# A change to a kernel

A Trainium2 kernel in raw Bass. Each change is traced through the code before it is run; then its result is given, and at the end why.

## The inputs

From the reference program:

~~~python
D_MODEL = 1024
BATCH = 1
SEQ = 512
DEPTH = 2
CHUNK = 64
Q_BLOCK = 128
N_MIXERS = 2
N_A = (DEPTH + 1) // 2
N_B = DEPTH // 2
MLA_HEADS = 8
MLA_NOPE = 128
MLA_ROPE = 64
MLA_V = 128
MLA_Q_RANK = 384
MLA_KV_RANK = 256
MLA_IN = MLA_Q_RANK + MLA_KV_RANK + MLA_ROPE
ROPE_THETA = 10000.0
DIFF_HEADS = 8
DIFF_HEAD_DIM = 64
DIFF_V = 2 * DIFF_HEAD_DIM
DIFF_IN = 3 * DIFF_HEADS * 2 * DIFF_HEAD_DIM
D_FF = -(-8 * D_MODEL // (3 * 256)) * 256
ALPHA = (2 * DEPTH) ** 0.25
BETA = (8 * DEPTH) ** -0.25
LN_EPS = 1e-5
RMS_EPS = 1e-6
NEG_BIG = -1e30
N_EVEN = (DEPTH + 1) // 2
N_ODD = DEPTH // 2
D_A = D_MODEL // 2
A_CONV = 3
D_B = D_MODEL // 2
POOL_WINDOWS = (2, 4, 8, 16)
POOL_GROUPS = len(POOL_WINDOWS)
POOL_GC = D_B // POOL_GROUPS
EV_IN = 3 * D_A + D_B
EV_MIX = D_A + D_B
D_C = D_MODEL // 2
HEAD_DIM = 64
H_C = D_C // HEAD_DIM
D_D = D_MODEL // 2
D_CONV = 31
OD_IN = 3 * D_C + H_C + 2 * D_D
OD_MIX = D_C + D_D
D_FF_2 = int(math.ceil((8 * D_MODEL / 3) / 256) * 256)
def setup_inputs(seed=0):
    out = dict(first_inputs(seed))
    for name, value in second_inputs(seed + 1).items():
        if name != "x":
            out[name + "_2"] = value
    return out
def setup_inputs(seed=0):
    import zlib
    import numpy as np
    out = dict(_drawn_inputs(seed))
    spreads = {}
    factors = {'mla_g_q': 8.0,
     'mla_g_kv': 8.0,
     'diff_lam_k1': 8.0,
     'diff_lam_q2': 8.0,
     'diff_g_sub': 23.6,
     'od_forget_b_2': 39.016,
     'od_dw_b_2': 8.0,
     'od_cn_g_2': 6.058,
     'od_cn_b_2': 8.0,
     'ev_pool_scale_2': 3.378}
    for name, (base, spread) in spreads.items():
        noise = np.random.default_rng([zlib.crc32(name.encode()), seed]).standard_normal(out[name].shape)
        drawn = base * np.exp(spread * noise) if base else spread * noise
        out[name] = __import__('jax').numpy.asarray(drawn.astype(out[name].dtype))
    for name, factor in factors.items():
        out[name] = (out[name] * factor).astype(out[name].dtype)
    return out
~~~

## The kernel

This version passes the check below. Parts that the changes do not touch are left out, as marked.

~~~python
import itertools
import math
from contextlib import ExitStack
import concourse.bass as bass
import numpy as np
from concourse import mybir
F32 = mybir.dt.float32
F32R = mybir.dt.float32r
ALU = mybir.AluOpType
ACT = mybir.ActivationFunctionType
P = 128
S = 512
NB = S // P
D = 1024
KD = D // P
# ... lines 16 to 20 left out
HALF = 512
# ... lines 22 to 24 left out
GLU_BANKS = ((0, 1), (0, 1), (2, 0), (1, 2))
# ... lines 26 to 29 left out
TAPS = 31
CONV_BANK = (7, 4, 5, 3)
DIAGONALS = 4
COUNTS = (D // 2, QR, KVR, P)
WINDOWS = (2, 4, 8, 16)
PADC, PADW = TAPS - 1, 16
PADDING = (56, 136)
PCOL, _n = {}, 0
for _name, _w in (("g_c", 5), ("g_sub", 1), ("conv_w", 12), ("pool_s", 4),
                  ("dw_w", 4 * TAPS), ("dw_b", 4), ("cn_g", 4), ("cn_b", 4), ("lam", 4), ("f_b", 1)):
# ... lines 40 to 43 left out
for _name, _w in (("ident", P), ("dist", S), ("causal", P), ("invcnt", 64), ("slopes", 8)):
    CCOL[_name] = _n
    _n += _w
NCON = _n
RCOL = {"cos": 0, "sin": S, "mask": 2 * S}
OUT = (2048,) * 4
DOWN = ((4, 4, 4), (2, 4, 4))
# ... lines 51 to 59 stand in the diff
        if sizes is None:
            down = 0
            for half in range(2):
                for j in range(HID[half]):
                    units.append((name + "_gu", HID[0] * half + j, 2048))
                for n in DOWN[half] * 2:
                    units.append((name + "_dn", down, HALF * n))
# ... lines 67 to 74 left out
        off = PLACED.get((name, i))
# ... lines 76 to 107 left out
    def at(self, d=0):
        return self.n + d
    def add(self, k=1):
        self.n += k
def build(nc, x, xT, par, con, rcon, gb, w, out):
    ctx = ExitStack()
    with ctx:
        def sb(name, shape, dt=F32, stack=ctx):
            return stack.enter_context(nc.sbuf_tensor(name, shape, dt))
        def sem(name):
            return ctx.enter_context(nc.semaphore(name))
# ... lines 119 to 134 left out
        idle = ExitStack()
# ... lines 136 to 139 left out
        idle = ExitStack()
        fPT1 = sb("fPT1", [P, NB, S], F32, idle)
        idle.close()
        idle = ExitStack()
        mPT1 = sb("mPT1", [P, NB, S], F32, idle)
        idle.close()
        idle = ExitStack()
# ... lines 147 to 149 left out
        XH = sb("XH", [P, KD, S], F32R)
        XL = sb("XL", [P, KD, S], F32R)
# ... lines 152 to 162 left out
        ident = cons[:, CCOL["ident"]:CCOL["ident"] + P]
# ... lines 164 to 219 left out
        idle = ExitStack()
        ect = sb("ect", [P, NB, 2 * P], F32, idle)
        ezt = sb("ezt", [P, NB, 2 * P], F32, idle)
        idle.close()
# ... lines 224 to 226 left out
        eu = [sb(f"eu{i}", [P, PADW + S], F32, ph) for i in range(3)]
        ph.close()
        ph = ExitStack()
        lf_stack = ExitStack()
        lfz, lfa, lfe, lfu, lfl, lfs, lfc, lf0 = (sb(f"lf{n}", [8, S], F32, lf_stack) for n in "zaeulsc0")
# ... lines 232 to 237 stand in the diff
        fK = [sb(f"fK{i}", [P, S], F32, ph) for i in range(2)]
        fV = [sb(f"fV{i}", [P, NB, P], F32, ph) for i in range(2)]
        fVT = sb("fVT", [P, S], F32, ph)
        idle = ExitStack()
        fB1 = [sb(f"fB1{m}", [P, S], F32, idle) for m in range(2)]
        idle.close()
        dg = [sb(f"dg{i}", [P, 2 * P], F32R, ph) for i in range(DIAGONALS)]
        idle = ExitStack()
        fBD0 = sb("fBD0", [P, S], F32, idle)
        idle.close()
        cum = sb("cum", [8, S], F32, ph)
        fz = [sb(f"fz{i}", [P, PADC + S], F32, ph) for i in range(4)]
        idle = ExitStack()
        fYL = sb("fYL", [P, 2, S], F32R, idle)
        idle.close()
        fzH = sb("fzH", [P, PADC + S], F32R, ph)
        fzL = sb("fzL", [P, PADC + S], F32R, ph)
        cwH = sb("cwH", [P, TAPS], F32R, ph)
        cwL = sb("cwL", [P, TAPS], F32, ph)
# ... lines 257 to 263 left out
        bank = [ctx.enter_context(nc.psum_tensor(f"bank{i}", [P, S], F32)) for i in range(8)]
# ... lines 265 to 272 left out
        tile_done = sem("tile_done")
        tile_free = sem("tile_free")
        gate_done = sem("gate_done")
# ... lines 276 to 292 left out
        act_hi = sem("act_hi")
        act_lo = sem("act_lo")
# ... lines 295 to 298 left out
        xn_ready = sem("xn_ready")
# ... lines 300 to 304 left out
        var_ready = sem("var_ready")
        root_ready = sem("root_ready")
        latent_lo = sem("latent_lo")
        first_in = [sem(f"first_in{k}") for k in range(KD)]
        first_hi = sem("first_hi")
# ... lines 310 to 315 stand in the diff
        dg_used = sem("dg_used")
        conv_done = sem("conv_done")
        conv_kept = sem("conv_kept")
        to_rows = sem("to_rows")
# ... lines 320 to 340 left out
        def _(sp):
# ... lines 342 to 354 left out
            def load_norm(norm):
                sp.wait_ge(*((xn_ready, 8 * norm) if norm else (va_free, 16)))
# ... lines 357 to 361 left out
            norms = Count()
            for u in range(2, len(UNITS)):
                load(u)
                if u == FIRST_UNIT["mla_o"] + 2:
                    sp.wait_ge(w_used, FIRST_UNIT["mla_o"])
# ... lines 367 to 371 left out
            for t in range(NB):
                for d in range(2):
                    sp.wait_ge(xn_ready, 8 * 7 + 2 * t + d + 1)
                    sp.dma_start(out[t, :, d * HALF:(d + 1) * HALF], X[:, t, d * HALF:(d + 1) * HALF]).then_inc(stored, 16)
            sp.wait_ge(stored, 16 * 2 * NB)
        @block.scalar
        def _(act):
            unit, tiles, srcs, auxf, gates, small = (Count() for _ in range(6))
            def split_w(n=1):
                for _ in range(n):
                    name, i, size, off, overlaps = UNITS[unit.n]
                    arrivals = unit.n // SEMS + (1 if unit.n % SEMS else 0)
                    act.wait_ge(raw_ready[unit.n % SEMS], 16 * arrivals)
                    if overlaps >= 0:
                        act.wait_ge(w_used, overlaps + 1)
                    act.copy(whi[:, off:off + size], raw[:, off:off + size]).then_inc(hi_ready, 1)
                    unit.add()
            def split_x(dst, src):
                act.wait_ge(src_ready, srcs.at(1))
                act.copy(dst, src).then_inc(act_hi, 1)
                srcs.add()
            def split_at(dst, src, sem_, value):
                act.wait_ge(sem_, value)
                act.copy(dst, src).then_inc(act_hi, 1)
            halves = Count()
            earlies = Count()
            def layer_norm(banks, early):
                for t in range(NB):
                    if t == 3 and early:
                        split_w()
                    for d in range(2):
                        act.wait_ge(xt_done, halves.at(1))
                        act.copy(XH[:, 4 * d:4 * d + 4, t * P:(t + 1) * P],
                                 bank[banks[(2 * t + d) % 4]][:].rearrange("p (k q) -> p k q", q=P)).then_inc(xh_ready, 1)
                        halves.add()
            def ffn(last=False):
                split_w(2)
                for t in range(NB):
                    act.wait_ge(tile_done, tiles.at(t + 1))
                    act.activation(silt[:, t, :], bank[4 + t][:, 0:2 * P], ACT.Silu).then_inc(gate_done, 1)
                tiles.add(NB)
                gates.add(NB)
                for half in range(2):
                    n = HID[half]
                    for j in range(0 if half else 2, n):
                        split_w()
                        i = gates.n % 2
                        act.wait_ge(tile_done, tiles.at(1))
                        if gates.n >= 2:
                            act.wait_ge(tile_free, tiles.at(-2))
                        act.activation(sil[i][:], bank[2 * i][:], ACT.Silu).then_inc(gate_done, 1)
                        gates.add()
                        tiles.add(2)
                        act.wait_ge(tile_free, tiles.at())
                        act.copy(HH[:, j, :], hf[i][:]).then_inc(act_hi, 1)
                        if half == 0 and j == 2:
                            for e in range(2):
                                earlies.add()
                                act.wait_ge(et_done, earlies.at())
                                act.copy(HH[:, e, :], bank[4 + e][:]).then_inc(eh_ready, 1)
                    if half == 0:
                        split_w(6)
                    else:
                        split_w(4 if last else 5)
# ... lines 436 to 456 left out
            def exp_row(row, negcol, sumcol):
                rows_.add()
                act.wait_ge(lg_free, rows_.at())
                act.activation(row, row, ACT.Exp, bias=negcol, scale=-1.0, accum_out=sumcol).then_inc(exp_done, 1)
# ... lines 461 to 463 left out
            def scale_row(row, col):
                act.activation(row, row, ACT.Copy, scale=col).then_inc(p_ready, 1)
            def keep_p(pt, b, qb):
# ... lines 467 to 469 left out
                act.copy(pt[:, 0:qb + 1, qb * P:n], bank[b][:, 0:n].rearrange("p (k q) -> p k q", q=P)).then_inc(tr_free, 1)
            split_w()
            tiles.add(7)
            def mla_high(p):
                for m in range(2):
                    vax.add()
                    act.wait_ge(va_done, vax.at())
                    act.copy(XH[:, 2 * p + m, :], bank[6 + m][:]).then_inc(oh_ready, 1)
# ... lines 478 to 504 left out
            def distances(h):
                slope = CCOL["slopes"] + h
                act.activation(dB[h % 2][:], dist, ACT.Copy, scale=cons[:, slope:slope + 1]).then_inc(db_ready, 1)
            def high_head(h):
                vax.add()
                act.wait_ge(va_free, vax.at())
                act.copy(YH[:, h, :], dO[h % 2][:]).then_inc(act_hi, 1)
# ... lines 512 to 537 left out
            for t in range(NB):
                act.wait_ge(tile_done, tiles.at(t + 1))
                act.copy(ect[:, t, :], bank[t][:, 0:2 * P]).then_inc(ec_ready, 1)
            split_w(3)
            for j in range(4):
                split_x(EPH[:, j, :], EP[:, j, :])
            tiles.add(12)
            split_w(3)
            for j in range(4):
                split_at(EPH[:, j, :], EY[:, 4 + j, :], tile_free, tiles.at(j + 1))
            tiles.add(4)
            split_w(2)
            tiles.add(4)
            for j in range(4):
                split_at(EAH[:, j, :], EY[:, j, :], tile_free, tiles.at(j - 3))
# ... lines 553 to 572 stand in the diff
            small.add()
            act.wait_ge(small_act, small.at())
            act.activation(lfs[:], lfa[:], ACT.Sigmoid).then_inc(small_act, 1)
            small.add()
            act.activation(lfe[:], lfa[:], ACT.Exp, scale=-1.0).then_inc(small_act, 1)
            act.wait_ge(small_dve, 2)
# ... lines 579 to 591 stand in the diff
                    ins = act.activation(fC[:, i, :], bank[CONV_BANK[i]][:], ACT.Identity, bias=pcol("dw_b", i))
                else:
                    ins = act.copy(fC[:, i, :], bank[CONV_BANK[i]][:])
                ins.then_inc(conv_kept, 1)
            def keep_rows(t):
                act.wait_ge(to_rows, t + 1)
                act.copy(fz[t][:, 0:S], bank[3][:]).then_inc(rows_kept, 1)
            def keep_cols(c):
                act.wait_ge(to_cols, c + 1)
                act.copy(fC[:, c, :], bank[3][:]).then_inc(cols_kept, 1)
            def gate_biases(p):
# ... lines 603 to 611 stand in the diff
            act.wait_ge(rows_out, 16)
            gate_biases(0)
            diagonals(range(16, 20))
            sigmoid(2)
            diagonals(range(20, TAPS))
            keep_conv(1, conv_done, 1)
            keep_conv(0, dg_used, TAPS)
            split_w()
            sigmoid(3)
            split_w()
            keep_conv(2, conv_done, 2)
            tiles.add(3)
            def odd_high(k):
                vax.add()
                act.wait_ge(va_done, vax.at())
                act.copy((fYH if k < 2 else XH)[:, k, :], bank[6][:]).then_inc(oh_ready, 1)
            for s in range(17):
# ... lines 629 to 652 left out
                if s == 8:
                    act.wait_ge(cn_ready, 1)
                    for t in range(NB):
                        act.activation(fz[t][:, 0:S], fz[t][:, 0:S], ACT.Identity, bias=st[:, 3 * NB + t:3 * NB + t + 1],
                                       scale=root[:, t:t + 1]).then_inc(rows_scaled, 1)
                if s in (9, 10):
                    keep_cols((1, 3)[s - 9])
                if s == 11:
                    act.wait_ge(cols_kept, 4)
                    for c in range(4):
                        act.activation(fC[:, c, :], fC[:, c, :], ACT.Silu, bias=pcol("cn_b", c), scale=pcol("cn_g", c)).then_inc(swished, 1)
                if qb == 1 and p < 3 or s in (12, 14):
                    split_w()
                if s == 12:
                    act.wait_ge(tile_free, tiles.at())
# ... lines 668 to 677 left out
        def _(pool):
            unit, his, whis = Count(), Count(), Count()
            def split_w(n=1):
                for _ in range(n):
                    name, i, size, off, overlaps = UNITS[unit.n]
                    pool.wait_ge(hi_ready, whis.at(1))
                    pool.tensor_tensor(wlo[:, off:off + size], raw[:, off:off + size],
                                       whi[:, off:off + size].bitcast(F32), ALU.subtract).then_inc(lo_ready, 1)
                    unit.add()
                    whis.add()
# ... lines 688 to 691 left out
            def split_x(dst, src, hi):
                pool.wait_ge(act_hi, his.at(1))
                pool.tensor_tensor(dst, src, hi.bitcast(F32), ALU.subtract).then_inc(act_lo, 1)
                his.add()
            vars_, norms = Count(), Count()
# ... lines 697 to 700 left out
            def layer_norm():
                for t in range(NB):
                    norms.add()
                    pool.wait_ge(tvar_ready, norms.at())
                    pool.tensor_tensor(troot[:, t:t + 1], tvar[:, t:t + 1], neg_half[:, 0:1], ALU.pow).then_inc(troot_ready, 1)
            def ffn(last=False):
                pool.wait_ge(xn_ready, 2 * norms.n)
                split_w(3)
                for half in range(2):
                    for j in range(0 if half else 2, HID[half]):
                        split_w()
                        split_x(HL[:, j, :], hf[j % 2][:], HH[:, j, :])
                    if half == 0:
                        split_w(6)
                    else:
                        split_w(4 if last else 5)
# ... lines 717 to 740 left out
            pool.wait_ge(xn_ready, 2 * norms.n)
# ... lines 742 to 751 left out
            layer_norm()
            ffn()
            layer_norm()
            pool.wait_ge(xn_ready, 2 * norms.n)
            split_w(5)
            for j in range(4):
                split_x(EPL[:, j, :], EP[:, j, :], EPH[:, j, :])
            split_w(3)
            for j in range(4):
                split_x(EPL[:, j, :], EY[:, 4 + j, :], EPH[:, j, :])
            split_w(2)
            for j in range(4):
                split_x(EAL[:, j, :], EY[:, j, :], EAH[:, j, :])
            split_w(3)
# ... lines 766 to 774 stand in the diff
                    pool.tensor_tensor(fBD[p % 2][m], fB[p % 2][m][:].rearrange("p (k q) -> p k q", q=P),
                                       causal.unsqueeze(1).to_broadcast([P, NB, P]), ALU.add).then_inc(gate_ready, 1)
            diagonal_biases(0)
            split_w(2)
            diagonal_biases(1)
            split_w()
            diagonal_biases(2)
            split_w()
            inverse_root()
            diagonal_biases(3)
            split_w(2)
            for k in (4, 5, 6, 7):
                split_x(XL[:, k, :], fC[:, k - 4, :], XH[:, k, :])
            split_w()
            split_w(2)
            layer_norm()
            ffn(True)
            layer_norm()
        @block.tensor
        def _(pe):
            unit, tiles, los, aux, accs, norms, ins_, roots, probs, lgs, trs, vas = (Count() for _ in range(12))
            freed = {}
            used_up = [0]
            def begin_unit(retire=1):
                pe.wait_ge(lo_ready, unit.at(1))
                off = UNITS[unit.n][3]
                used_up[0] += retire if unit.n else 0
                unit.add()
                return off
# ... lines 804 to 807 left out
            def claim(b):
                if b in freed:
                    pe.wait_ge(*freed[b])
            def tile_end(ins, b):
                ins.then_inc(tile_done, 1)
                tiles.add()
                freed[b] = (tile_free, tiles.n)
            def product(out, off, xh, xl, start, stop):
                release(pe.matmul(out, whi[:, off:off + P], xh, start=start, stop=False))
                pe.matmul(out, whi[:, off:off + P], xl, start=False, stop=False)
                return pe.matmul(out, wlo[:, off:off + P], xh, start=False, stop=stop)
# ... lines 819 to 827 left out
            def opening(nt, ks=range(KD)):
                off = begin_unit() - ks[0] * nt * P
                def lhs(wt, k, t):
                    return wt[:, off + (k * nt + t) * P:off + (k * nt + t + 1) * P]
                for k in ks:
                    if k % 4 == 0:
                        pe.wait_ge(xh_ready, norms.at(k // 4 - 1))
                    for which in (whi, wlo):
                        for t in range(nt):
                            if k == 0 and which is whi:
                                claim(t)
                            release(pe.matmul(bank[t][:], lhs(which, k, t), XH[:, k, :], start=k == 0 and which is whi, stop=False))
                for k in ks:
                    if k % 4 == 0:
                        pe.wait_ge(xl_ready, norms.at(k // 4 - 1))
                    for t in range(nt):
                        ins = pe.matmul(bank[t][:], lhs(whi, k, t), XL[:, k, :], start=False, stop=k == KD - 1)
                        if k == KD - 1:
                            tile_end(ins, t)
            def unit_into(banks):
                off = begin_unit()
                for t, b in enumerate(banks):
                    tile(b, [off + (k * len(banks) + t) * P for k in range(KD)])
# ... lines 851 to 859 left out
            def first_steps(off, ks, source, first, depth, b0, early=0):
                for k in ks:
                    xh, xl = source(k)
                    if k >= early:
                        pe.wait_ge(act_lo, los.at(k + 1 - early))
# ... lines 865 to 891 left out
            def v_transposes(b, src, ready):
                pe.wait_ge(tile_free, ready)
# ... lines 894 to 957 left out
            def early_units(b0=4):
                def part(t, i, off):
                    rows, out, ks = slice(t * P, (t + 1) * P), bank[b0 + t][:], range(4 * i, 4 * i + 4)
                    pe.wait_ge(xh_ready, norms.at(2 * t + i + 1))
# ... lines 962 to 967 left out
                    pe.wait_ge(xl_ready, norms.at(2 * t + i + 1))
# ... lines 969 to 983 left out
            def early_transposes():
                pe.wait_ge(tile_free, tiles.at(-2))
# ... lines 986 to 993 left out
            def token_transposes(t):
                if norms.n == 14 * NB:
                    return
                for d in range(2):
                    b = tb0[0] + (2 * t + d) % 4
                    pe.wait_ge(xn_ready, norms.at(2 * t + d + 1))
# ... lines 1000 to 1037 left out
            def ffn(values=False):
                for half in range(2):
                    n, first = HID[half], 0 if half else 2
                    for j in range(first, n):
                        unit_tiles(2, 2 * (j % 2))
                        if half == 0 and j == 2:
                            early_transposes()
                    if first:
                        pe.wait_ge(early_lo, earlies.at())
                    ends = list(itertools.accumulate(DOWN[half], initial=0))
                    groups = [range(a, b) for a, b in zip(ends, ends[1:])]
                    for ks in groups:
                        first_steps(begin_unit(), ks, hidden, ks[0], n, 4, first)
                    los.add(n - first)
                    tb0[0] = 4
                    last_units(groups, hidden, n, 0, half == 1, values)
# ... lines 1054 to 1122 left out
            for s in range(16):
                p, qb = divmod(s, 4)
                i, n = p % 2, (qb + 1) * P
                if qb == 0:
                    pe.wait_ge(tile_free, tiles.at())
# ... lines 1128 to 1187 left out
            for s in range(32):
                h, j = divmod(s, 4)
                i, n = h % 2, (j + 1) * P
                if j == 0:
                    pe.wait_ge(tile_free, tiles.at(-1 if h in (2, 4, 6) else 0))
# ... lines 1193 to 1226 left out
            pe.wait_ge(tile_free, tiles.at(-1))
# ... lines 1228 to 1235 left out
            unit_into((6, 7))
            unit_into((4, 5))
            off = begin_unit()
            for i in range(4):
                pe.wait_ge(act_lo, los.at(i + 1))
                claim(i)
                tile_end(product(bank[i][:], off + i * P, EPH[:, i, :], EPL[:, i, :], True, True), i)
            los.add(4)
            unit_into((4, 5))
            unit_into((6, 7))
            def mixed(k):
                return (EPH[:, k, :], EPL[:, k, :]) if k < 4 else (EAH[:, k - 4, :], EAL[:, k - 4, :])
# ... lines 1248 to 1254 stand in the diff
                    d, z = dg[k % DIAGONALS], slice(k, k + S)
                    pe.matmul(bank[7][:], d[:, 0:P], fzH[:, z], start=k == 0, stop=False)
                    pe.matmul(bank[7][:], d[:, 0:P], fzL[:, z], start=False, stop=False)
                    pe.matmul(bank[7][:], d[:, P:2 * P], fzH[:, z], start=False, stop=k == TAPS - 1).then_inc(dg_used, 1)
            def rows_of(t):
                pe.wait_ge(conv_kept, 4)
                claim(3)
                for c in range(4):
                    ins = pe.transpose(bank[3][:, c * P:(c + 1) * P], fC[:, c, t * P:(t + 1) * P], ident)
                ins.then_inc(to_rows, 1)
                freed[3] = (rows_kept, t + 1)
            def cols_of(c):
                pe.wait_ge(rows_scaled, NB)
                claim(3)
                for t in range(NB):
                    ins = pe.transpose(bank[3][:, t * P:(t + 1) * P], fz[t][:, c * P:(c + 1) * P], ident)
                ins.then_inc(to_cols, 1)
                freed[3] = (cols_kept, c + 1)
            def odd_attend(p):
                pe.wait_ge(tr_free, trs.n)
                claim(6)
                for m in range(2):
                    half = slice(64 * m, 64 * m + 64)
# ... lines 1278 to 1288 stand in the diff
            conv_taps(range(16, TAPS))
            freed[3], freed[4], freed[5], freed[7] = ((conv_kept, n) for n in (4, 1, 3, 2))
            unit_into(GLU_BANKS[3])
            unit_into((0, 6, 7))
            out_ready = {k: (act_lo, los.at(k - 3)) for k in (4, 5, 6, 7)}
# ... lines 1294 to 1298 left out
            for s in range(16):
                p, qb = divmod(s, 4)
                i, n = p % 2, (qb + 1) * P
                if qb == 0:
                    pe.wait_ge(tile_free, tiles.at())
# ... lines 1304 to 1343 left out
        def _(dve):
            tiles, aux, los, steps, exps, gates, outs, roots, smalls, accs, norms, lgs, vas, recs, ohs = (Count() for _ in range(15))
# ... lines 1346 to 1350 left out
            def take(op, n=1):
                dve.wait_ge(tile_done, tiles.at(n))
                op().then_inc(tile_free, n)
                tiles.add(n)
# ... lines 1355 to 1383 left out
            def low_half(t, d, banks):
                dve.wait_ge(xh_ready, 8 * norms.n + 2 * t + d + 1)
                cols = slice(t * P, (t + 1) * P)
                dve.tensor_tensor(XL[:, 4 * d:4 * d + 4, cols], bank[banks[(2 * t + d) % 4]][:].rearrange("p (k q) -> p k q", q=P),
                                  XH[:, 4 * d:4 * d + 4, cols].bitcast(F32), ALU.subtract).then_inc(xl_ready, 1)
            def token_norm(b0, tbanks, scale):
# ... lines 1390 to 1393 left out
                for t in range(NB):
# ... lines 1395 to 1401 left out
                    if t == 0:
                        dve.wait_ge(gb_in, 16 * (norms.n + 1))
                    for d in range(2):
                        dve.scalar_tensor_tensor(xhalf(t, d), xhalf(t, d), moment[:, t, 0:1], GB[:, d * HALF:(d + 1) * HALF],
                                                 ALU.subtract, ALU.mult).then_inc(step, 1)
                        steps.add()
                    dve.wait_ge(troot_ready, 4 * norms.n + t + 1)
                    for d in range(2):
                        dve.wait_ge(step, steps.at(d - 1))
                        dve.scalar_tensor_tensor(xhalf(t, d), xhalf(t, d), troot[:, t:t + 1], GB[:, D + d * HALF:D + (d + 1) * HALF],
                                                 ALU.mult, ALU.add).then_inc(xn_ready, 1)
# ... lines 1413 to 1418 left out
            def ffn():
                for t in range(NB):
                    dve.wait_ge(gate_done, gates.at(t + 1))
                    take(lambda: dve.tensor_tensor(hft[:, t, :], silt[:, t, :], bank[4 + t][:, 2 * P:4 * P], ALU.mult))
                gates.add(NB)
                for half in range(2):
                    for j in range(0 if half else 2, HID[half]):
                        i = j % 2
                        dve.wait_ge(gate_done, gates.at(1))
                        if los.n > 1:
                            dve.wait_ge(act_lo, los.at(-1))
                        take(lambda: dve.tensor_tensor(hf[i][:], sil[i][:], bank[2 * i + 1][:], ALU.mult), 2)
                        gates.add()
                        los.add()
                        if half == 0 and j == 3:
                            for e in range(2):
                                earlies.add()
                                dve.wait_ge(eh_ready, earlies.at())
                                dve.tensor_tensor(HL[:, e, :], bank[4 + e][:], HH[:, e, :].bitcast(F32), ALU.subtract).then_inc(early_lo, 1)
                    if half == 0:
                        for d in range(2):
                            for t in range(NB):
                                add_half(t, d, (4, 0)[d] + t, ALPHA)
                        dve.wait_ge(acc_free, accs.at())
                    else:
                        token_norm(0, (4, 5, 6, 7), 1.0)
# ... lines 1445 to 1469 left out
            def normalise(A, i, qb, col):
# ... lines 1471 to 1475 left out
                dve.tensor_scalar(row, row, A["rinv"][:, col:col + 1], None, ALU.mult).then_inc(p_ready, 1)
# ... lines 1477 to 1482 left out
            for k in range(KD):
                dve.wait_ge(first_in[k], 32)
                link(dve.tensor_copy(XH[:, k, :], xs[:, k, :]))
                dve.tensor_tensor(XL[:, k, :], xs[:, k, :], XH[:, k, :].bitcast(F32), ALU.subtract).then_inc(x_split, 1)
            dve.wait_ge(raw_ready[1], 16)
            link(dve.tensor_copy(whi[:, 3072:6144], raw[:, 3072:6144]))
            dve.tensor_tensor(wlo[:, 3072:6144], raw[:, 3072:6144], whi[:, 3072:6144].bitcast(F32),
                              ALU.subtract).then_inc(dve_split, 1)
            dve.wait_ge(par_in, 48)
            dve.tensor_tensor(lam[:, 0:2], parm[:, PCOL["lam"]:PCOL["lam"] + 4:2], parm[:, PCOL["lam"] + 1:PCOL["lam"] + 4:2],
                              ALU.mult).then_inc(small_dve, 1)
            dve.tensor_scalar(gsub[:], pcol("g_sub"), 1.0 - LAMBDA_INIT, None, ALU.mult)
            cosT, sinT, maskT = (rtab[:, RCOL[n]:RCOL[n] + S] for n in ("cos", "sin", "mask"))
            def rope(dst, b):
                dve.wait_ge(tile_done, tiles.at(1))
                for q in range(4):
                    a, o = 32 * q, 32 * (q ^ 1)
                    dve.tensor_tensor(shift[o:o + 32, :], bank[b][a:a + 32, :], sinT[a:a + 32, :], ALU.mult).then_inc(step, 1)
# ... lines 1501 to 1503 left out
                dve.wait_ge(tile_free, tiles.at())
                dve.tensor_tensor(dst[:], dst[:], shift[:], ALU.add).then_inc(rope_ready, 1)
            def latent_tile(j, b, dst, begin, end):
                c = Cf[:, j, :]
                dve.wait_ge(tile_done, tiles.at(1))
                link(dve.tensor_copy(c, bank[b][:]))
                take(lambda: dve.tensor_tensor((dst if begin else sqt)[:], c, bank[b][:], ALU.mult))
                if not begin:
                    dve.wait_ge(tile_free, tiles.at())
# ... lines 1513 to 1521 left out
            def low_latents(js):
                for j in js:
                    dve.wait_ge(act_hi, (3, 4, 5, 1, 2)[j])
                    dve.tensor_tensor(CL[:, j, :], Cf[:, j, :], CH[:, j, :].bitcast(F32), ALU.subtract).then_inc(latent_lo, 1)
# ... lines 1526 to 1572 left out
            def weights_of_row(s, j):
# ... lines 1574 to 1578 left out
                dve.scalar_tensor_tensor(dL[i][0][:, 0:n], dL[i][1][:, 0:n], ratio[:, i:i + 1], dL[i][0][:, 0:n],
                                         ALU.mult, ALU.add).then_inc(p_ready, 1)
# ... lines 1581 to 1586 left out
            def head_value(h):
                o = dO[h % 2][:]
                if h > 1:
                    dve.wait_ge(act_lo, los.at(h - 1))
# ... lines 1591 to 1631 left out
            def pool_tile(i):
# ... lines 1633 to 1635 left out
                dve.wait_ge(tile_free, tiles.at())
# ... lines 1637 to 1643 left out
                dve.tensor_tensor(EP[:, i, 0:PADW], EP[:, i, 0:PADW], eu[0][:, PADW:2 * PADW], ALU.subtract).then_inc(src_ready, 1)
# ... lines 1645 to 1659 left out
            for i in (2, 3):
                b = (6, 4)[i - 2]
                copy_tile(ec[:], b)
                dve.wait_ge(tile_free, tiles.at())
                take(lambda: dve.tensor_tensor(ez[:, 2:2 + S], bank[b + 1][:], ec[:], ALU.mult))
                dve.wait_ge(tile_free, tiles.at())
                conv_tile(i)
            los.add(4)
            for i in range(4):
                take(lambda: dve.tensor_scalar(EY[:, 4 + i, :], bank[i][:], pcol("pool_s", i), None, ALU.mult))
            for i in range(4):
                take(lambda: dve.tensor_tensor(EY[:, i, :], bank[4 + i][:], EY[:, i, :], ALU.mult))
# ... lines 1672 to 1679 stand in the diff
                take(lambda: dve.tensor_tensor(fz[i][:, PADC:], fsig[:], bank[GLU_BANKS[i][0]][:], ALU.mult), 2)
                dve.wait_ge(tile_free, tiles.at())
            taps_left = [(i, k) for i in range(1, 4) for k in range(TAPS)]
            def taps(n):
                for _ in range(n):
                    i, k = taps_left.pop(0)
                    acc, wk = bank[CONV_BANK[i]][:], pcol("dw_w", 4 * k + i)
                    if k == 0:
                        ins = dve.tensor_scalar(acc, fz[i][:, 0:S], wk, pcol("dw_b", i), ALU.mult, ALU.add)
                    else:
                        ins = dve.scalar_tensor_tensor(acc, fz[i][:, k:k + S], wk, acc, ALU.mult, ALU.add)
                    if k < TAPS - 1:
# ... lines 1692 to 1702 stand in the diff
            dve.wait_ge(small_dve, 2)
            link(dve.scalar_tensor_tensor(lfc[:], lfu[:], 1.0, lfe[:], ALU.subtract, ALU.subtract))
            link(dve.scalar_tensor_tensor(lfc[:], lfc[:], -1.0 / HD_SCALE, lfs[:], ALU.mult, ALU.mult))
            smalls.add()
            dve.wait_ge(small_act, smalls.at())
# ... lines 1708 to 1715 stand in the diff
            def forget_logits(s, m, qb, col, b):
                n0 = qb * P
                out = fL[s % 2][m]
                dve.wait_ge(lg_done, lgs.at(1))
                lgs.add()
                first = BIG
                if qb:
                    first = partmax[:, col:col + 1]
                    link(dve.tensor_tensor_reduce(
                        out=out[:, 0:n0], in0=bank[b][:, 0:n0], in1=fB[s // 4 % 2][m][:, 0:n0], scale=-HD_SCALE, scalar=BIG,
                        op0=ALU.add, op1=ALU.min, accum_out=first))
                dve.tensor_tensor_reduce(
                    out=out[:, n0:n0 + P], in0=bank[b][:, n0:n0 + P], in1=fBD[s // 4 % 2][m][:, qb, :], scale=-HD_SCALE,
# ... lines 1729 to 1736 left out
            for s in range(17):
# ... lines 1738 to 1755 left out
                taps(min(5, len(taps_left)))
# ... lines 1757 to 1760 left out
                    row_stats(2)
                if s == 8:
                    row_stats(3)
                    dve.tensor_scalar(st[:, 2 * NB:3 * NB], moment[:, :, 1], LN_EPS, None, ALU.add).then_inc(var_ready, 1)
                    roots.add()
# ... lines 1766 to 1772 stand in the diff
    f = lambda a: np.asarray(a)
    def ktiles(m):
        return m.reshape(m.shape[0] // P, P, m.shape[1]).transpose(1, 0, 2)
    def unit(m, size=None):
        u = ktiles(m).reshape(P, -1)
        return u if size is None or u.shape[1] == size else np.pad(u, ((0, 0), (0, size - u.shape[1])))
    def down(m, depths):
        starts = np.cumsum((0,) + depths)
        units = [unit(m[a * P:b * P, d * HALF:(d + 1) * HALF], 4 * HALF) for d in range(2) for a, b in zip(starts, starts[1:])]
        return np.stack(units)
    w = {}
    win = f(inp["mla_w_in"])[0]
    kr = win[:, 640:704]
    w["mla_in"] = np.stack([unit(win[:, 0:384]), unit(np.concatenate([win[:, 384:640], kr, kr], 1))][::-1])
# ... lines 1787 to 1804 left out
    win = f(inp["diff_w_in"])[0].reshape(KD, P, 3, 8, P)
# ... lines 1806 to 1808 left out
    late = [late[h // 2, :, 4 * (h % 2):4 * (h % 2) + 4].reshape(P, 512) for h in range(6)] + [late[3].reshape(P, 1024)]
    w["diff_qk"] = qk[0:1]
    w["diff_in"] = np.stack([np.pad(np.concatenate([q, v], 1), ((0, 0), (0, 1024 - v.shape[1]))) for q, v in zip(qk[1:], late)])
    w["diff_o"] = down(f(inp["diff_w_o"])[0], (4, 4))
    win = f(inp["ev_w_in_2"])[0].reshape(KD, P, 4, 4, P)
    u, b = (win[:, :, i].reshape(KD, P, 2, 2, P).transpose(2, 1, 0, 3, 4).reshape(2, P, 2048) for i in (3, 0))
    cv = win[:, :, 1:3].transpose(3, 1, 0, 2, 4).reshape(4, P, 2048)
    pool = f(inp["ev_pool_w_2"])[0].transpose(1, 0, 2).reshape(P, 512)
    early = win[:, :, 1:3, 0:2].reshape(2, 4, P, HALF).transpose(0, 2, 1, 3).reshape(2, P, 2048)
    w["ev_in"] = np.concatenate([early, u, cv[2:]])
    w["ev_pool"], w["ev_b"] = pool[None], b
    m = f(inp["ev_w_out_2"])[0]
    w["ev_o"] = down(np.concatenate([m[D // 2:], m[:D // 2]]), (4, 4))
# ... lines 1822 to 1828 stand in the diff
    cols = lambda a: f(a).reshape(-1, P).T
    pad = lambda a: np.pad(f(a).reshape(-1, 1), ((0, P - f(a).size), (0, 0)))
    par = np.concatenate([
        cols(inp["mla_g_q"]), cols(inp["mla_g_kv"]), cols(inp["diff_g_sub"]), cols(inp["ev_conv_w_2"]),
        cols(inp["ev_pool_scale_2"]), cols(inp["od_dw_w_2"]), cols(inp["od_dw_b_2"]), cols(inp["od_cn_g_2"]),
# ... lines 1834 to 1836 left out
    norms = []
    for tag in ("", "_2"):
        for layer in range(2):
            for kind in ("ln_mix", "ln_ffn"):
                row = np.concatenate([f(inp[f"{kind}_g{tag}"])[layer], f(inp[f"{kind}_b{tag}"])[layer]])
# ... lines 1842 to 1851 left out
    for g, win in enumerate(WINDOWS):
# ... lines 1853 to 1875 left out
~~~

## The check

Each version is built for the chip and then run in the instruction-level simulator with its race detector on. The run must end, and the outputs must be finite and agree with the reference within bounds. A version can fail by a data race, a semaphore race, a deadlock, NaN or inf, wrong values, a read of memory that it has not written, or a refusal by the build. The simulator fills memory that was never written with NaN and refuses most reads of bytes that still belong to an earlier tile.

## Change 1, to the kernel above

~~~diff
--- before.py
+++ after.py
@@ -51,9 +51,9 @@
 STREAM = [("mla_in", (3072, 3072)), ("mla_pair", (2176,) * 4), ("mla_o", OUT), ("ffn0", None),
           ("diff_v", (2048,) * 2), ("diff_qk", (2048,)), ("diff_in", (2560,) * 6 + (3072,)), ("diff_o", OUT), ("ffn1", None),
           ("ev_in", (2048,) * 6), ("ev_pool", (512,)), ("ev_b", (2048,) * 2), ("ev_o", OUT), ("ffn2", None),
-          ("od_glu0", (2048,)), ("od_f", (1024,)), ("od_glu", (2048,) * 3), ("od_in", (3072,) * 4), ("od_o", OUT),
+          ("od_early", (2048,) * 2), ("od_f", (1024,)), ("od_glu", (2048,) * 2), ("od_in", (3072,) * 4), ("od_o", OUT),
           ("ffn3", None)]
-PLACED = {("mla_o", 1): 4096, ("od_f", 0): 4096}
+PLACED = {("mla_o", 1): 4096, ("od_f", 0): 4096, ("od_glu", 1): 4096}
 def unit_table():
     units = []
     for name, sizes in STREAM:
@@ -232,6 +232,10 @@
         lf_stack.close()
         fL = [[sb(f"fL{i}{m}", [P, S], F32, ph) for m in range(2)] for i in range(2)]
         fPT = [sb("fPT0", [P, NB, S], F32, ph), fPT1]
+        idle = ExitStack()
+        sgt = sb("sgt", [P, NB, 2 * P], F32, idle)
+        zt = sb("zt", [P, NB, 2 * P], F32, idle)
+        idle.close()
         fC = sb("fC", [P, 4, S], F32, ph)
         fYH = sb("fYH", [P, 2, S], F32R, ph)
         fQ = [sb(f"fQ{i}", [P, S], F32, ph) for i in range(2)]
@@ -310,6 +314,10 @@
         first_lo = sem("first_lo")
         x_split = sem("x_split")
         rope_ready = sem("rope_ready")
+        gz_done = sem("gz_done")
+        z_kept = sem("z_kept")
+        z_high = sem("z_high")
+        z_low = sem("z_low")
         cw_hi = sem("cw_hi")
         cw_lo = sem("cw_lo")
         dg_ready = sem("dg_ready")
@@ -553,20 +561,34 @@
             split_w(3)
             layer_norm((0, 1, 2, 3), True)
             ffn()
-            layer_norm((4, 5, 6, 7), False)
+            layer_norm((4, 5, 6, 7), True)
+            def diagonals(ks):
+                for k in ks:
+                    if k >= DIAGONALS:
+                        act.wait_ge(dg_used, k - DIAGONALS + 1)
+                    d = dg[k % DIAGONALS]
+                    act.activation(d[:, 0:P], ident, ACT.Copy, scale=cwH[:, k:k + 1].bitcast(F32))
+                    act.activation(d[:, P:2 * P], ident, ACT.Copy, scale=cwL[:, k:k + 1]).then_inc(dg_ready, 1)
             def sigmoid(i):
                 act.wait_ge(tile_done, tiles.at(2))
-                if i:
-                    act.wait_ge(tile_free, tiles.at())
+                act.wait_ge(tile_free, tiles.at())
                 act.activation(fsig[:], bank[GLU_BANKS[i][1]][:], ACT.Sigmoid).then_inc(gate_done, 1)
                 gates.add()
                 tiles.add(2)
-            split_w(2)
             act.copy(cwH[:], parm[:, PCOL["dw_w"]:PCOL["dw_w"] + 4 * TAPS:4]).then_inc(cw_hi, 1)
-            sigmoid(0)
-            act.wait_ge(tile_free, tiles.at())
-            act.copy(fzH[:], fz[0][:]).then_inc(act_hi, 1)
             split_w()
+            for t in range(NB):
+                act.wait_ge(tile_done, tiles.at(t + 1))
+                act.activation(sgt[:, t, :], bank[t][:, 2 * P:4 * P], ACT.Sigmoid).then_inc(gate_done, 1)
+            gates.add(NB)
+            tiles.add(NB)
+            split_w()
+            act.wait_ge(gz_done, 1)
+            act.copy(fz[1][:, PADC:], bank[5][:]).then_inc(z_kept, 1)
+            act.wait_ge(gz_done, 2)
+            act.copy(fzH[:, PADC:], bank[6][:]).then_inc(z_high, 1)
+            act.wait_ge(cw_lo, 1)
+            diagonals(range(0, 4))
             tiles.add(1)
             act.wait_ge(tile_free, tiles.at())
             act.activation(lfa[:], lfz[:], ACT.Abs).then_inc(small_act, 1)
@@ -579,13 +601,6 @@
             act.activation(lfl[:], lfu[:], ACT.Ln).then_inc(small_act, 1)
             small.add(2)
             split_w()
-            def diagonals(ks):
-                for k in ks:
-                    if k >= DIAGONALS:
-                        act.wait_ge(dg_used, k - DIAGONALS + 1)
-                    d = dg[k % DIAGONALS]
-                    act.activation(d[:, 0:P], ident, ACT.Copy, scale=cwH[:, k:k + 1].bitcast(F32))
-                    act.activation(d[:, P:2 * P], ident, ACT.Copy, scale=cwL[:, k:k + 1]).then_inc(dg_ready, 1)
             def keep_conv(i, sem_, value):
                 act.wait_ge(sem_, value)
                 if i == 0:
@@ -603,9 +618,6 @@
                 for m in range(2):
                     h = 2 * p + m
                     act.dma_start(fB[p % 2][m][:], gate_rows[h:h + 1, :].to_broadcast([P, S])).then_inc(gate_in[p % 2], 16)
-            act.wait_ge(cw_lo, 1)
-            diagonals(range(0, 4))
-            sigmoid(1)
             act.wait_ge(cum_ready, 1)
             act.dma_start(gate_rows, cum[:]).then_inc(rows_out, 16)
             diagonals(range(4, 16))
@@ -766,9 +778,8 @@
             layer_norm()
             ffn()
             layer_norm()
-            split_w(2)
-            split_x(fzL[:], fz[0][:], fzH[:])
-            split_w(2)
+            pool.wait_ge(xn_ready, 2 * norms.n)
+            split_w(4)
             def diagonal_biases(p):
                 pool.wait_ge(gate_in[p % 2], 32 * (p // 2 + 1))
                 for m in range(2):
@@ -1248,7 +1259,7 @@
             for ks in OUT_KS:
                 out_steps(begin_unit(), ks, mixed)
             out_units(mixed)
-            ffn()
+            ffn(True)
             def conv_taps(ks):
                 for k in ks:
                     pe.wait_ge(dg_ready, k + 1)
@@ -1278,11 +1289,22 @@
                     ins = attend(6, half, fV[p % 2], half, fPT[m])
                 value_end(ins, 6)
                 out_ready[p] = (va_free, vas.n)
-            opening(2)
-            unit_into((2,))
-            unit_into(GLU_BANKS[1])
-            pe.wait_ge(act_lo, los.at(1))
-            los.add()
+            def z_transposes():
+                for e, b in ((1, 5), (0, 6)):
+                    claim(b)
+                    for t in range(NB):
+                        ins = pe.transpose(bank[b][:, t * P:(t + 1) * P], zt[:, t, e * P:(e + 1) * P], ident)
+                    ins.then_inc(gz_done, 1)
+                freed[5], freed[6] = (z_kept, 1), (z_low, 1)
+            off, gated = begin_unit(), tiles.at()
+            claim(2)
+            for k in range(KD):
+                if k == 3:
+                    pe.wait_ge(tile_free, gated)
+                    z_transposes()
+                ins = product(bank[2][:], off + k * P, XH[:, k, :], XL[:, k, :], k == 0, k == KD - 1)
+            tile_end(ins, 2)
+            pe.wait_ge(z_low, 1)
             claim(7)
             conv_taps(range(0, 16))
             unit_into(GLU_BANKS[2])
@@ -1672,8 +1694,8 @@
             los.add(KD)
             out_projection()
             ffn()
-            for i in range(4):
-                dve.memset(fz[i][:, 0:PADC], 0.0)
+            for z in (fzH, fzL, *fz[1:]):
+                dve.memset(z[:, 0:PADC], 0.0)
             def glu(i):
                 dve.wait_ge(gate_done, gates.at(1))
                 gates.add()
@@ -1692,11 +1714,19 @@
                         link(ins)
                     else:
                         ins.then_inc(conv_done, 1)
-            glu(0)
             dve.wait_ge(cw_hi, 1)
             dve.tensor_tensor(cwL[:], parm[:, PCOL["dw_w"]:PCOL["dw_w"] + 4 * TAPS:4], cwH[:].bitcast(F32), ALU.subtract).then_inc(cw_lo, 1)
+            for t in range(NB):
+                dve.wait_ge(gate_done, gates.at(t + 1))
+                take(lambda: dve.tensor_tensor(zt[:, t, :], sgt[:, t, :], bank[t][:, 0:2 * P], ALU.mult))
+            gates.add(NB)
+            dve.wait_ge(z_high, 1)
+            dve.tensor_tensor(fzL[:, PADC:], bank[6][:], fzH[:, PADC:].bitcast(F32), ALU.subtract).then_inc(z_low, 1)
+            dve.wait_ge(z_kept, 1)
+            taps(3)
             take(lambda: dve.tensor_scalar(lfz[:], bank[2][0:8, :], parm[0:8, PCOL["f_b"]:PCOL["f_b"] + 1], None, ALU.add))
             link(dve.memset(lf0[:], 0.0))
+            taps(4)
             smalls.add(3)
             dve.wait_ge(small_act, smalls.at())
             dve.tensor_scalar(lfu[:], lfe[:], 1.0, None, ALU.add).then_inc(small_dve, 1)
@@ -1708,8 +1738,7 @@
             link(dve.scalar_tensor_tensor(lfz[:], lfz[:], 0.0, lfl[:], ALU.min, ALU.subtract))
             link(dve.scalar_tensor_tensor(lfz[:], lfz[:], -1.0 / HD_SCALE, lfc[:], ALU.mult, ALU.add))
             dve.tensor_tensor_scan(cum[:], lfz[:], lf0[:], 0.0, ALU.add, ALU.add).then_inc(cum_ready, 1)
-            glu(1)
-            taps(TAPS)
+            taps(TAPS - 7)
             glu(2)
             taps(TAPS)
             glu(3)
@@ -1766,7 +1795,7 @@
                     dve.wait_ge(root_ready, roots.at())
                     dve.scalar_tensor_tensor(st[:, 3 * NB:4 * NB], moment[:, :, 0], -1.0, root[:], ALU.mult, ALU.mult).then_inc(cn_ready, 1)
             assert not taps_left
-            los.add(5)
+            los.add(4)
             out_projection()
             ffn()
 def host_layout(inp):
@@ -1822,7 +1851,9 @@
     win = f(inp["od_w_in_2"])[0]
     w["od_f"] = unit(win[:, 1536:1664])[None]
     glu = win[:, 1544:2568].reshape(KD, P, 2, 4, P).transpose(3, 1, 0, 2, 4).reshape(4, P, 2048)
-    w["od_glu0"], w["od_glu"] = glu[0:1], glu[1:]
+    early = np.concatenate([win[:, 1544:1544 + 2 * P], win[:, 2056:2056 + 2 * P]], 1)
+    w["od_early"] = early.reshape(2, 4, P, HALF).transpose(0, 2, 1, 3).reshape(2, P, 2048)
+    w["od_glu"] = glu[2:]
     w["od_in"] = win[:, 0:1536].reshape(KD, P, 3, 4, P)[:, :, vqk].transpose(3, 1, 0, 2, 4).reshape(4, P, 3072)
     m = f(inp["od_w_out_2"])[0].reshape(KD, P, D)
     w["od_o"] = down(np.concatenate([m[k] for k in ODD_SETS[0] + ODD_SETS[1]]), (4, 4))
~~~

### Trace

1. The hunks, in order.
   - STREAM/PLACED: `od_glu0` becomes two `od_early` units, `od_glu` drops from three units to two, and `("od_glu", 1): 4096` is added.
   - SBUF: `sgt` and `zt`, 4 KiB per partition each, on an idle stack closed before `fC`, so they lie on the bytes that follow.
   - Semaphores `gz_done`, `z_kept`, `z_high`, `z_low`.
   - ACT: `layer_norm(..., True)`; `diagonals` defined earlier; `sigmoid(0)` and `sigmoid(1)` replaced by four token sigmoids from banks 0-3; copies from banks 5 and 6; `diagonals(range(0, 4))` moved earlier.
   - Pool: the `fzL` split is removed and four unit splits stay.
   - PE: `ffn(True)`; `z_transposes`; `od_f` through `product` into bank 2; the unit for `GLU_BANKS[1]` is gone.
   - DVE: pads, gating, `fzL`, taps divided 3+4+24, and `los.add(4)`.
   - Host: packing of the new units.

2. `sgt`/`zt` against `fC`. `fC` is 4*512*4 = 8192 bytes and the two new tiles are 2*4096, so they coincide with it exactly. Can `fC` be written while they are live? `sgt` is read by DVE for `zt`, before the taps. `keep_conv(1, conv_done, 1)` writes `fC[:,1]` after DVE finishes all 31 taps of channel tile 1. `zt` is read by the transposes, whose end raises `gz_done`, which ACT waited for at 2 before any `keep_conv`. Closed.

3. Tile counts. Old: 2 (opening) + 1 (`od_f`) + 2 (glu1) = 5. New: 4 early tiles + 1. ACT has `tiles.add(NB)` then `tiles.add(1)`; DVE has four takes then the `lfz` take. Both reach 5 before `sigmoid(2)` and `glu(2)`. The body of `early_units` is mostly left out, but the even mixer's consumer reads banks 0-3 after the same kind of call.

4. `act_hi`/`act_lo`. ACT loses the `fzH` increment, Pool loses one `split_x`, PE loses `los.add()`, DVE goes from 5 to 4. `out_ready` uses `los.at(k - 3)`, offsets 1 to 4 for the four high halves. Consistent.

5. Pads. `dve.memset(z[:, 0:PADC], 0.0)` now also writes `fzH` and `fzL`, which are F32R. PE reads `fzH[:, z]` after `z_low`, a later increment on DVE's queue. Is tap 0's read of `fz[1]`'s pad ordered after its memset? `z_kept` follows ACT's copy, `gz_done`, the PE transposes, `tile_free` and earlier DVE work, so the chain passes through the later DVE takes. Columns `PADC:` come from ACT (`fz[1]`, `fzH`) and DVE (`fzL`). Zero needs no rounding; an F32R memset is legal so far as the printed lines show.

6. Banks 5 and 6. ACT reads bank 6 and raises `z_high`; DVE waits for it before its own read of bank 6. The Trainium skill says that two engines in one bank and quadrant collide, reads included; this order keeps them apart. The transposes write fp32 into fp32 banks. Closed.

7. Unit splits on ACT. A non-last `ffn` ends with `split_w(5)`, against 4 in the last, so it runs one unit ahead and `od_early` 0 is split there. `layer_norm(..., True)` splits `od_early` 1. The first new `split_w()` is `od_f`, the next (after the sigmoids) `od_glu` 0, and the one after the `Ln` activation `od_glu` 1. That is five units, matching 2+1+2. Pool has one ahead plus `split_w(4)`, also five.

8. Is each of those splits able to start? `split_w` contains `if overlaps >= 0: act.wait_ge(w_used, overlaps + 1)`. On PE, `begin_unit` does `used_up[0] += retire if unit.n else 0`, so `od_f` is retired only when the next unit begins, and the count is passed on by `release(...)` around a matmul of that next unit. `conv_taps` and `z_transposes` contain no `release` and no `begin_unit`.

9. `od_f`'s retirement. `od_f` has 1024 columns placed at 4096, covering 4096-5120. `od_glu` 1 has 2048 columns, now also placed at 4096, covering 4096-6144. They overlap whatever the unseen default placement does. So `overlaps` for `od_glu` 1 is at least the index of `od_f`, and ACT's split must wait until `od_f` has been retired.
   In the old order the glu1 unit followed `od_f` before any conv tap, so its first matmul retired `od_f`. In the new order the next `begin_unit` after `od_f` is inside `unit_into(GLU_BANKS[2])`.

10. What lies between on PE? `pe.wait_ge(z_low, 1)`, `claim(7)`, `conv_taps(range(0, 16))`, then `unit_into(GLU_BANKS[2])`. Trips of the tap loop: k = 0 waits `dg_ready` 1, k = 3 waits 4, k = 4 waits 5, k = 15 waits 16. ACT's `diagonals(range(0, 4))` comes before the gate chain, so 1 to 4 arrive and taps 0-3 run.
   `dg_ready` 5 comes from `diagonals(range(4, 16))`, which ACT issues after the `Ln` activation, after the `split_w()` for `od_glu` 1, and after `cum_ready`.

11. Is there any other way round? ACT is in order, so `diagonals(4..)` cannot pass the blocked split. PE blocks at tap 4 and cannot begin `od_glu` 0, so `w_used` does not cover `od_f`. Pool's split of `od_glu` 1 needs ACT's `hi_ready` and raises nothing of use. DVE raises `cum_ready` but neither `w_used` nor `dg_ready`.
   Could `release` on `od_f`'s own eight products count `od_f`? By `begin_unit`, its start retires only what came before it. The body of `release` is left out, but `used_up` gains nothing between that point and the next `begin_unit`. The cycle closes.

12. Does an earlier place block? The split of `od_glu` 0 sits before the copies from banks 5 and 6. Its default offset is unseen; had it overlapped `od_f`, the same cycle would close one step sooner, through `z_low`. Otherwise the early units are released at the latest by PE's `od_f` matmuls at k = 0, before `pe.wait_ge(tile_free, gated)` at k = 3, and the sigmoids feeding that wait precede this split. Either way the outcome is a hang.

13. Host packing. `early` takes columns 1544 to 1799 and 2056 to 2311, values then gates, two 128-column groups of each. ACT's sigmoid reads `2 * P:4 * P` and DVE multiplies by `0:2 * P`. `e = 1` goes through bank 5 to `fz[1]`, `e = 0` through bank 6 to `fzH`/`fzL`. Correct.

14. Weighing. The data path, counts and overlays hold as printed. The F32R pad memset is only a slight doubt. The fault independent of schedule is the cycle: ACT waits for `od_f`'s weights to be retired, PE retires them only after tap 15, and taps from 4 on need diagonals that ACT issues after that wait. The forecast is a deadlock.

Verdict before the run: it deadlocks (chance of passing: 7 in 100).

### Result

The version was refused by the build.

~~~text
AssertionError: memset: ap has dtype dt.float32r, which MEMSET cannot write (the compiler back end fails NEFF generation with NCC_IXCG864, an ISA check); memset a float32 bitcast of the access pattern instead, ap.bitcast(dt.float32), which fills it with the constant's float32 bits (a float32r matmul truncates the low 12 mantissa bits of whatever the tile holds)
  line 1904, in kernel: build(nc, ap["x"], ap["xT"], ap["par"], ap["con"], ap["rcon"], ap["gb"], {k: ap[f"w_{k}"] for k in w}, out)
  line 1365, in build: @block.vector
  line 1698, in _: dve.memset(z[:, 0:PADC], 0.0)
~~~

## Trying a fix

The build rejects `dve.memset(z[:, 0:PADC], 0.0)` because MEMSET cannot write `dt.float32r`. The change's loop over `(fzH, fzL, *fz[1:])` set it off: `fzH` and `fzL` are F32R, whereas the old loop touched only F32 tiles. Step 5 wrongly allowed it. The repair needs zero words through a float32 bitcast; zero survives the truncation named in the message.

Behind the refusal stands the cycle of steps 9 to 11: ACT's split of `od_glu` 1 waits for `od_f`'s retirement, which follows tap 15, while tap 4 needs `diagonals(range(4, 16))`, issued after that split. The split must follow those diagonals. Dropping its `PLACED` entry instead would likely put it under `od_in` 0. The other printed memset, of `lf0`, is F32.

~~~diff
--- before.py
+++ after.py
@@ -601,5 +601,4 @@
             act.activation(lfl[:], lfu[:], ACT.Ln).then_inc(small_act, 1)
             small.add(2)
-            split_w()
             def keep_conv(i, sem_, value):
                 act.wait_ge(sem_, value)
@@ -622,4 +621,5 @@
             act.dma_start(gate_rows, cum[:]).then_inc(rows_out, 16)
             diagonals(range(4, 16))
+            split_w()
             act.wait_ge(rows_out, 16)
             gate_biases(0)
@@ -1695,6 +1695,8 @@
             out_projection()
             ffn()
-            for z in (fzH, fzL, *fz[1:]):
+            for z in fz[1:]:
                 dve.memset(z[:, 0:PADC], 0.0)
+            for z in (fzH, fzL):
+                dve.memset(z[:, 0:PADC].bitcast(F32), 0.0)
             def glu(i):
                 dve.wait_ge(gate_done, gates.at(1))
~~~

The bitcast gives MEMSET a legal type. With all sixteen diagonals issued, PE can pass tap 15 and begin `od_glu` 0, whose first matmul likely retires `od_f` through the left-out `release`; ACT's split can then run before `sigmoid(2)`. Unit order and counts stay equal on ACT and Pool, and Pool's next wait, on `gate_in`, follows the split. Left-out default offsets and the body of `early_units` remain the risk, but a pass is more likely than not. Chance of passing: 73 in 100.

The patched version passed the check.

The run bears out the float32 bitcast: the build accepts it and the check passes; the patched version was not run on a chip. The patch cures the refusal for the check. The moved `split_w()` was not run alone, so neither the cycle nor that hunk's need is proven. Given up is the early split of `od_glu` 1, now behind `cum_ready` and diagonals 4 to 15.

## Why change 1 failed

The deciding rule comes from the build's message: a memset takes no float32r destination. Before the change, the pads of `fzH` and `fzL` were produced by whole-tile writes, `act.copy(fzH[:], fz[0][:])` and `split_x(fzL[:], fz[0][:], fzH[:])` on Pool, which are other instructions. The builder asserts while tracing the vector block, so the wait cycle of the trace had no run in which to show.

On a chip. The build refuses this version, so no program exists and nothing reaches a chip.

The trace in hindsight. Step 5 reached the right line and let it go: "an F32R memset is legal so far as the printed lines show". That closed the step on the absence of a rule. The printed code offered a warning: both pad tiles are declared `F32R`, and the two printed memsets in the old version, on `fz` and `lf0`, go to F32 tiles. An operand type new to its instruction was the thing to rank first, because a build refusal precedes any hang. Step 14 called the memset "only a slight doubt", which was the wrong weight. The end of step 12, "Either way the outcome is a hang", and the forecast of a deadlock in step 14 were false for this version, which never ran.

The cycle in steps 9 to 11 is a second fault on paper. It is likely real, but no run showed it: the first version never got past the build, and the patched version had the split moved already. It rests on the left-out body of `release` and on the left-out lines that set `overlaps`. Steps 8 to 10 hold as readings of the printed order.

To carry over. When a change adds a memset or points one at other tiles, check the declared dtype of each destination: a float32r access pattern is refused, and a float32 bitcast of it is accepted.
